# Two-block transformer forward pass with mixed attention, recurrence and expert lookup

A Trainium2 kernel in raw Bass, and a series of changes to it. Each change is traced through the code, then its result is given.

The kernel streams weight pages through a four-slot `ring`: the sync engine loads a page, and from page `SPLIT0` on the ScalarE copies it to `w_hi` as F32R and GpSimd then writes the remainder to `w_lo`. From that page on the TensorE multiplies pages with split activations. Outside the branch stage it accumulates a tile in one of four rotating PSUM banks, and it raises `page_done` on the last matmul of a page; `bank_free` holds a bank until the tile's reader has raised the stage's `_out` semaphore. In the feed-forward up stage the VectorE scales each tile into `up_h`, the ScalarE and the VectorE apply a three-tap convolution in `up_u`, and Silu and a product fill `glu`, which is split into `ff_hi` and `ff_lo` for the down stage. Large SBUF arenas are reused from stage to stage at fixed word offsets. All order between engines comes from explicit semaphore counts and a few barriers.

## The inputs

The reference program's inputs, by name, type and shape:

~~~text
x: float32 [1, 256, 1024]
mem: float32 [1, 256, 1024]
norm1_g: float32 [1, 1024]
w_in: float32 [1, 1024, 6912]
shift_mu: float32 [1, 1792]
decay_w0: float32 [1, 512]
decay_w2: float32 [1, 64, 512]
iclr_a0: float32 [1, 512]
iclr_a2: float32 [1, 64, 512]
gate_g2: float32 [1, 128, 512]
k_k: float32 [1, 512]
k_a: float32 [1, 512]
r_k: float32 [1, 8, 64]
lnx_g: float32 [1, 512]
lnx_b: float32 [1, 512]
vres_v0: float32 [0, 512]
vres_v1: float32 [0, 512, 32]
vres_v2: float32 [0, 32, 512]
sb_q_norm_g: float32 [1, 64]
sb_k_norm_g: float32 [1, 64]
mem_norm_g: float32 [1, 1024]
w_mem_kv: float32 [1, 1024, 1024]
mem_q_norm_g: float32 [1, 128]
mem_k_norm_g: float32 [1, 128]
w_branch: float32 [1, 3, 512, 1024]
w_out: float32 [1, 1024, 1024]
norm2_g: float32 [1, 1024]
w_up: float32 [1, 1024, 5632]
conv_w: float32 [1, 3, 5632]
conv_b: float32 [1, 5632]
w_down: float32 [1, 2816, 1024]
norm1_g_2: float32 [1, 1024]
w_in_2: float32 [1, 1024, 3584]
rec_lb_logits_2: float32 [2, 512]
rec_norm_g_2: float32 [1, 512]
w_out_2: float32 [1, 1024, 1024]
norm2_g_2: float32 [1, 1024]
peer_wq_2: float32 [1, 1024, 2048]
peer_subkeys_2: float32 [1, 8, 2, 128, 128]
peer_u_2: float32 [1, 16384, 1024]
peer_v_2: float32 [1, 16384, 1024]
normf_g_2: float32 [1024]
~~~

## The kernel

This version passes the check below. Parts that the changes do not touch are left out, as marked.

~~~python
import numpy as np
import concourse.bass as bass
from concourse import mybir
F32 = mybir.dt.float32
U32 = mybir.dt.uint32
F32R = mybir.dt.float32r
ALU = mybir.AluOpType
ACT = mybir.ActivationFunctionType
AX = mybir.AxisListType
P = 128
T = 256
D = 1024
KT = D // P
RH, RHD = 8, 64
SH, SHD = 8, 64
MH, MHD = 4, 128
MEM = 256
FF = 2816
FT = FF // P
BH, BHD = 8, 64
GH = 4
NK, TOPK, PH = 128, 16, 8
SLOTS = 4
PAGE = 8 * P
BIG = 3.0e38
DECAY_SCALE = -float(np.exp(-0.5))
N_IN_A, N_SBV, N_MK, N_MV, N_GATE = 26, 4, 4, 4, 24
N_BR, N_OUT, N_UP, N_DOWN = 12, 8, 2 * FT, FT
N_IN2, N_TOK2, N_OUT2, N_WQ = 20, 8, 8, 16
STAGES = ["in_a", "sbv", "mk", "mv", "gate", "branch", "out", "up", "down", "in2", "tok2", "out2", "wq"]
COUNTS = [N_IN_A, N_SBV, N_MK, N_MV, N_GATE, N_BR, N_OUT, N_UP, N_DOWN, N_IN2, N_TOK2, N_OUT2, N_WQ]
PAGE0 = {s: sum(COUNTS[:i]) for i, s in enumerate(STAGES)}
N_PAGES = sum(COUNTS)
SPLIT0 = PAGE0["branch"]
TILED = [s for s in STAGES if s != "branch"]
TILES = {s: 8 if s == "down" else COUNTS[STAGES.index(s)] for s in TILED}
TILE0 = {s: sum(TILES[x] for x in TILED[:i]) for i, s in enumerate(TILED)}
OWNER = [(s, i) for s in TILED for i in range(TILES[s])]
DOWN_END = [PAGE0["down"] + (FT * (j + 1) - 1) // 8 + 1 for j in range(KT)]
VECS = [("mu", 14), ("norm1_g", 8), ("decay_w0", 4), ("iclr_a0", 4), ("k_k", 4), ("k_a", 4), ("r_k", 4),
# ... lines 41 to 43 left out
VCOL = {n: sum(c for _, c in VECS[:i]) for i, (n, _) in enumerate(VECS)}
N_VEC = sum(c for _, c in VECS)
LEVELS = [1, 2, 4, 8, 16, 32, 64]
C_IDENT, C_ONES, C_BLK64, C_INCL, C_STRICT, C_SUFFIX, C_LEVEL = [P * i for i in range(7)]
C_ALIBI = C_LEVEL + P * len(LEVELS)
C_IOTA = C_ALIBI + 2 * T
N_CONST = C_IOTA + TOPK
SQ = {n: i + 1 for i, n in enumerate(["kk", "bonus", "sbq", "sbk", "mq", "mk", "gn_var", "hn"])}
SUM = {n: i + 1 for i, n in enumerate(["kk", "bonus", "sbq", "sbk", "mq", "mk", "gn_mean", "gn_var", "hn"])}
ROOT = {n: i + 1 for i, n in enumerate(["kk", "sbq", "sbk", "mq", "mk", "gn_var", "hn"])}
# ... lines 54 to 71 left out
def build(nc, A):
    sems = {}
    def S(name):
        if name not in sems:
            sems[name] = nc.semaphore(name).__enter__()
        return sems[name]
    def sb(name, shape, dt=F32):
        return nc.sbuf_tensor(name, shape, dt).__enter__()[tuple(slice(None) for _ in shape)]
# ... lines 80 to 84 left out
    ARENA = 41200
    bank = [nc.psum_tensor(f"bank{i}", [P, 512], F32).__enter__() for i in range(8)]
    def room(name, size):
        space = nc.sbuf_tensor(name, [P, size], F32)
        whole = space.__enter__()
        def at(off, *shape):
            n = int(np.prod(shape))
            assert off + n <= size, (name, off, n)
            v = whole[:, off:off + n]
            if len(shape) == 2:
                v = v.rearrange("p (a b) -> p a b", b=shape[1])
            if len(shape) == 3:
                v = v.rearrange("p (a b c) -> p a b c", b=shape[1], c=shape[2])
            if len(shape) == 4:
                v = v.rearrange("p (a b c d) -> p a b c d", b=shape[1], c=shape[2], d=shape[3])
            return v
        return space, at
    space1, at = room("arena_mix", ARENA)
    def two(ap, b):
        return ap.rearrange("p (a b) -> p a b", b=b)
    def cst(c, n=P):
        return const[:, c:c + n]
    ident, ones, blk64 = cst(C_IDENT), cst(C_ONES), cst(C_BLK64)
    def many(ap, n):
        return ap.unsqueeze(1).broadcast_to([ap.shape[0], n, ap.shape[1]])
    def each(ap, n):
        return ap.unsqueeze(2).broadcast_to([ap.shape[0], ap.shape[1], n])
    def V(name, i=0):
        return vec[:, VCOL[name] + i:VCOL[name] + i + 1]
# ... lines 114 to 126 left out
    AR = at(W0 + 11264, 4, 2, 2, P)
# ... lines 128 to 133 left out
    Y = at(W0 + 16664, 4, T)
    free = [W0 + 512 * i for i in range(14)] + [W0 + 17688, W0 + 18200] + [2048 + 512 * i for i in range(6)] \
        + [512 * i for i in range(4)] + [11776 + 8 * T + 512 * i for i in range(6)]
    MT, DD, DT, PP, CT, RB, KA, RK = ([at(free[4 * b + g], 4, P) for g in range(4)] for b in range(8))
    Gs, Us = at(W0 + 18712, 512), at(W0 + 19224, 512)
    Vtok_sq = logw
    norm_at = [(at(W0, KT, T), at(W0 + 2048, T), at(W0 + 9728, T)),
               (at(W0 + 7168, KT, T), at(W0 + 9216, T), at(W0 + 9472, T))]
    xg = at(W0 + 10240, KT, T)
    mem_raw = at(W0 + 4096, KT, T)
    zc = 3 * P
    sbz, sba, sbb = at(W0, 8, zc), at(W0 + 3072, 8, zc), at(W0 + 6144, 8, zc)
    att_z = [at(W0 + 10000 + 512 * i, 2, T) for i in range(2)]
    att_p = [at(W0 + 11024 + 512 * i, 2, T) for i in range(2)]
    att_t = [at(W0 + 12048 + 512 * i, 2, T) for i in range(2)]
    att_m = [at(W0 + 13072 + 8 * i, 2) for i in range(2)]
    att_s = [at(W0 + 13090 + 8 * i, 2) for i in range(2)]
    att_r = [at(W0 + 13110 + 8 * i, 2) for i in range(2)]
    merged = at(W0, KT, T)
    gated = at(W0 + 2048, 2, T)
    inv_at = {"sbq": at(17920, 4, T), "sbk": at(18944, 4, T), "mq": at(19968, 4, T), "mk": Y}
    space1.__exit__(None, None, None)
    w_hi, w_lo = (sb(n, [P, SLOTS, PAGE], F32R) for n in ("w_hi", "w_lo"))
    x_hi, x_lo = (sb(n, [P, KT, T], F32R) for n in ("x_hi", "x_lo"))
    YS_AT = W0 + 13400
    TYPED0 = 2 * SLOTS * PAGE + 2 * KT * T
    def typed(start, names, tiles):
        space = [nc.sbuf_tensor("under_" + names[0], [P, start - TYPED0], F32)] \
            + [nc.sbuf_tensor(n, [P, tiles, T], F32R) for n in names]
        out = [m.__enter__()[tuple(slice(None) for _ in range(d))] for m, d in zip(space, (2, 3, 3))]
        for m in reversed(space):
            m.__exit__(None, None, None)
        return out[1:]
    ys_hi, ys_lo = typed(YS_AT, ("ys_hi", "ys_lo"), 12)
    mg_hi, mg_lo = typed(YS_AT, ("mg_hi", "mg_lo"), KT)
    cat_hi, cat_lo = typed(TYPED0 + 9216, ("cat_hi", "cat_lo"), KT)
    ff_space = [nc.sbuf_tensor(n, [P, FT, T], F32R) for n in ("ff_hi", "ff_lo")]
    ff_hi, ff_lo = (m.__enter__()[:, :, :] for m in ff_space)
    space2, at2 = room("arena_ffn", 8192)
    HU, UU = 3, 6
    up_u = at2(768, UU, T)
    up_h = [bank[5 + i][:, 0:T] for i in range(HU)]
    up_s, glu = bank[4][:, 0:T], at2(2816, 2, T)
    norm_at += [(at2(3328, KT, T), at2(5376, T), at2(5632, T))]
    space2.__exit__(None, None, None)
    for m in reversed(ff_space):
        m.__exit__(None, None, None)
    _, at3 = room("arena_block2", ARENA - 2 * SLOTS * PAGE - 2 * KT * T)
    pj = at3(0, N_IN2, T)
    tok2 = at3(5120, 8, 2, P)
    cat = at3(7168, 8, T)
    bias_h = at3(9216, 8, 2 * T)
    hw = 13312
    hq, hk, hcum, hE, hQ, hK, hf = (at3(hw + 1024 * i, 4, T) for i in range(7))
    hacc = at3(hw + 7168, 2, 4, P)
    hx = at3(hw + 8192, 4, P)
    hmul = at3(hw + 8704, 8, P)
    lbv = at3(hw + 9728, 16)
    AT2 = hw + 9744
    att_z = [att_z, [at3(AT2 + 512 * i, 2, T) for i in range(2)]]
    att_p = [att_p, [at3(AT2 + 1024 + 512 * i, 2, T) for i in range(2)]]
    att_t = [att_t, [at3(AT2 + 2048 + 512 * i, 2, T) for i in range(2)]]
    att_m = [att_m, [at3(AT2 + 3072 + 2 * i, 2) for i in range(2)]]
    att_s = [att_s, [at3(AT2 + 3076 + 2 * i, 2) for i in range(2)]]
    att_r = [att_r, [at3(AT2 + 3080 + 2 * i, 2) for i in range(2)]]
    ATT = {"mem": 0, "moba": 1}
    norm_at += [(at3(20992, KT, T), at3(26140, T), at3(26396, T)), (at3(20992, KT, T), at3(23040, T), at3(23296, T)),
                (at3(20992, KT, T), at3(23040, T), at3(23296, T))]
    rtok = at3(26652, 4)
# ... lines 203 to 216 left out
    UVS = 8
# ... lines 218 to 223 left out
    diag = at3(27652, UVS, P)
    def bank_free(eng, tile):
        if tile >= SLOTS:
            stage, i = OWNER[tile - SLOTS]
            eng.wait_ge(S(stage + "_out"), i + 1)
    def bank_of(stage, i):
        return bank[(TILE0[stage] + i) % SLOTS]
    def done(eng, ins, sem, n):
        ins.then_inc(S(sem), 1)
        eng.wait_ge(S(sem), n)
    def chain(eng, name):
        n = [0]
        def step(ins):
            n[0] += 1
            done(eng, ins, name, n[0])
        return step
    def barrier(eng, k):
        eng.drain().then_inc(S("phase_done"), 1)
        eng.wait_ge(S("phase_done"), 3 * k)
    block = nc.Block().__enter__()
    @block.sync
    def _(sp):
        for half in range(2):
            r = slice(4 * half, 4 * half + 4)
            sp.dma_start(x[:, r, :], A["xT"][:, r, :]).then_inc(S(f"x_in{half}"), 16)
        def load(slot, page, n):
            sp.dma_start(ring[:, slot, :], page).then_inc(S(f"page_in{slot}"), 16)
        for s in range(SLOTS):
            load(s, A["pages"][s], 1)
        for page in range(SLOTS, N_PAGES):
            if page < SPLIT0 + SLOTS:
                sp.wait_ge(S("page_done"), page - SLOTS + 1)
            else:
                sp.wait_ge(S("lo_ready"), page - SLOTS - SPLIT0 + 1)
            load(page % SLOTS, A["pages"][page], 1)
        sp.wait_ge(S("final_out"), 1)
        sp.dma_start(A["out"], hn[:, :, :]).then_inc(S("out_stored"), 16)
        sp.wait_ge(S("out_stored"), 16)
    @block.tensor
    def _(pe):
        mm = nc.tensor.matmul
        def page_ready(page):
            if page >= SPLIT0:
                pe.wait_ge(S("lo_ready"), page - SPLIT0 + 1)
            else:
                pe.wait_ge(S(f"page_in{page % SLOTS}"), 16 * (page // SLOTS + 1))
        def products(page, hi, lo):
            slot = page % SLOTS
            if page < SPLIT0:
                return [(ring[:, slot, :], hi)]
            return [(w_hi[:, slot, :], hi), (w_hi[:, slot, :], lo), (w_lo[:, slot, :], hi)]
        def linear(stage, hi, lo=None, by_token=False, part=None, ready=None):
            first, n = part or (0, TILES[stage])
            for b in range(first, first + n):
                page = PAGE0[stage] + b
                page_ready(page)
                bank_free(pe, TILE0[stage] + b)
                out, ways = bank_of(stage, b), products(page, hi, lo)
                for tt in range(2 if by_token else 1):
                    for k in range(KT):
                        if ready and b == 0:
                            pe.wait_ge(S(ready), k + 1)
                        for n_, (w, y) in enumerate(ways):
                            w, y = w[:, k * P:(k + 1) * P], y[:, k, :]
                            flags = dict(start=k == 0 and n_ == 0, stop=k == KT - 1 and n_ == len(ways) - 1)
                            if by_token:
                                last = mm(out[:, tt * P:(tt + 1) * P], y[:, tt * P:(tt + 1) * P], w, **flags)
                            else:
                                last = mm(out[:, 0:T], w, y, **flags)
                last.then_inc(S("page_done"), 1)
        def down():
            for j in range(KT):
                bank_free(pe, TILE0["down"] + j)
                out = bank_of("down", j)
                for k in range(FT):
                    n = FT * j + k
                    page, at = PAGE0["down"] + n // 8, n % 8
                    if at == 0:
                        page_ready(page)
                    if j == 0:
                        pe.wait_ge(S("ff_split"), k + 1)
                    for n_, (w, y) in enumerate(products(page, ff_hi, ff_lo)):
                        last = mm(out[:, 0:T], w[:, at * P:(at + 1) * P], y[:, k, :], start=k == 0 and n_ == 0,
                                  stop=k == FT - 1 and n_ == 2)
                    if at == 7:
                        last.then_inc(S("page_done"), 1)
        def wide(page0, n, hi, lo=None):
            for k in range(n):
                page_ready(page0 + k)
                ways = products(page0 + k, hi, lo)
                for j in range(KT):
                    for n_, (w, y) in enumerate(ways):
                        last = mm(bank[j][:, 0:T], w[:, j * P:(j + 1) * P], y[:, k, :], start=k == 0 and n_ == 0,
                                  stop=k == n - 1 and n_ == len(ways) - 1)
                last.then_inc(S("page_done"), 1)
        def norm_sum(i):
            for k in range(KT):
                if i < 5:
                    pe.wait_ge(S(f"sq{i}"), k + 1)
                elif k == 0:
                    pe.wait_ge(S("sq5"), 1)
                last = mm(bank[4][:, 0:T], ones, norm_at[i][0][:, k, :], start=k == 0, stop=k == KT - 1)
            last.then_inc(S("norm_sum"), 1)
        def token_scale(i, b):
            for tt in range(2):
                last = nc.tensor.transpose(bank[b][:, tt * P:(tt + 1) * P], norm_at[i][2][:, tt * P:(tt + 1) * P], ident)
            last.then_inc(S("rtok_up"), 1)
        def head_sum(name, mat, src, b0, wait=True):
            if wait:
                pe.wait_ge(S("head_sq"), SQ[name])
            for j in range(2):
                last = mm(bank[b0 + j][:, :], mat, src[:, 2 * j:2 * j + 2, :], start=True, stop=True)
            last.then_inc(S("head_sum"), 1)
        linear("in_a", xg, part=(0, 1), ready="xg_ready")
        pe.wait_ge(S("const_in"), 16)
        norm_sum(0)
# ... lines 340 to 448 left out
        pe.wait_ge(S("y_copied"), 2)
        head_sum("gn_mean", blk64, Y, 4, wait=False)
        head_sum("gn_var", blk64, Vtok_sq, 6)
        barrier(pe, 2)
# ... lines 453 to 472 left out
        for h in range(SH):
# ... lines 474 to 476 left out
            mm(out[:, 0:P], v0, sba[:, h, 0:P], start=True, stop=True)
            mm(out[:, P:T], v0, sba[:, h, P:T], start=True, stop=False)
            mm(out[:, P:T], v1, sba[:, h, T:zc], start=False, stop=True).then_inc(S("sbo_up"), 1)
        pe.wait_ge(S("sbo_taken"), 1)
        def att_score(name, n, hd, q, k, h):
            ft, o = h // (P // hd), (h % (P // hd)) * hd
            for tt in range(2):
                last = mm(bank[4 + h % 2][:, tt * T:(tt + 1) * T], q[o:o + hd, ft, tt * P:(tt + 1) * P], k[o:o + hd, ft, :],
                          start=True, stop=True)
            last.then_inc(S("att_s"), 1)
# ... lines 487 to 495 left out
                att_score(name, n, hd, q, k, h + 2)
            pe.wait_ge(S("att_tc"), HEAD0[name] + h + 1)
            if h >= 1:
                pe.wait_ge(S("att_oc"), HEAD0[name] + h)
            for mt in range(2):
                last = mm(bank[7][o:o + hd, 0:T], v(ft, mt, o), att_t[ATT[name]][h % 2][:, mt, :], start=mt == 0, stop=mt == 1)
            last.then_inc(S("att_o"), 1)
        mem = ("mem", MH, MHD, proj[:, 22:26, :], mk)
        att_score(*mem, 0)
        att_score(*mem, 1)
        linear("gate", hn, part=(20, 4))
        for h in range(MH):
            att_out(*mem, lambda ft, mt, o: mv[:, ft, mt, :], h)
        barrier(pe, 3)
        for n in range(3):
            if n:
                pe.wait_ge(S("branch_taken"), n)
            pe.wait_ge(S("ys_split"), n + 1)
            wide(PAGE0["branch"] + 4 * n, 4, ys_hi[:, 4 * n:4 * n + 4, :], ys_lo[:, 4 * n:4 * n + 4, :])
        pe.wait_ge(S("branch_taken"), 3)
        linear("out", mg_hi, mg_lo)
        linear("up", x_hi, x_lo, part=(0, 1), ready="x2_split")
        norm_sum(2)
        linear("up", x_hi, x_lo, part=(1, N_UP - 1))
        down()
        linear("in2", x_hi, x_lo, part=(0, 1), ready="x3_split")
        norm_sum(3)
        linear("in2", x_hi, x_lo, part=(1, N_IN2 - 1))
        pe.wait_ge(S("norm_inv"), 4)
        token_scale(3, 5)
        for page in range(PAGE0["tok2"], PAGE0["tok2"] + N_TOK2, 2):
            page_ready(page + 1)
            slot, tile = page % SLOTS, TILE0["tok2"] + page - PAGE0["tok2"]
            bank_free(pe, tile + 1)
            ways = [(x_hi, w_hi), (x_lo, w_hi), (x_hi, w_lo)]
            for tt in range(2):
                for k in range(KT):
                    for n_, (y, w) in enumerate(ways):
                        last = mm(bank[(tile + tt) % SLOTS][:, 0:2 * P], y[:, k, tt * P:(tt + 1) * P], w[:, slot:slot + 2, k * P:(k + 1) * P],
                                  start=k == 0 and n_ == 0, stop=k == KT - 1 and n_ == len(ways) - 1)
            last.then_inc(S("page_done"), 2)
        barrier(pe, 4)
        moba = ("moba", BH, BHD, pj[:, 12:16, :], pj[:, 16:20, :])
        att_score(*moba, 0)
        att_score(*moba, 1)
# ... lines 541 to 553 left out
        for h in range(GH):
            out = bank[2 + h // 2]
            c0 = (h % 2) * T
            mm(out[:, c0:c0 + P], tok2[:, 4 + h, 0, :], hacc[:, 0, h, :], start=True, stop=True)
            mm(out[:, c0 + P:c0 + T], tok2[:, 4 + h, 1, :], hacc[:, 1, h, :], start=True, stop=False)
            last = mm(out[:, c0 + P:c0 + T], tok2[:, 4 + h, 0, :], hx[:, h, :], start=False, stop=True)
        last.then_inc(S("h_out"), 1)
        head_sum("hn", ones, hE, 0)
# ... lines 562 to 591 left out
        for tt in range(2):
            y = bank[2 * tt:2 * tt + 2]
            def add(slot, i, start, stop):
                pe.wait_ge(S("diag_ready"), i)
                for j in range(2):
                    last = mm(y[j][:, :], diag[:, slot, :], uv[slot][:, D + j * 512:D + (j + 1) * 512], start=start, stop=stop)
                last.then_inc(S("row_used"), 1)
# ... lines 599 to 613 left out
    def _(act):
        step = chain(act, "act_step")
        A_ = nc.scalar.activation
# ... lines 617 to 622 left out
        def norm_root(i):
            act.wait_ge(S("norm_mean"), i + 1)
            A_(norm_at[i][1], norm_at[i][1], ACT.Sqrt).then_inc(S("norm_root"), 1)
        def norm_tile(i, stage, k, gain):
            act.wait_ge(S(stage + "_out"), k + 1)
            A_(x_hi[:, k, :], x[:, k, :], ACT.Identity, scale=V(gain, k)).then_inc(S(f"x{i}_hi"), 1)
            A_(norm_at[i][0][:, k, :], x[:, k, :], ACT.Square).then_inc(S(f"sq{i}"), 1)
        def take_rtok(col, b):
            act.wait_ge(S("rtok_up"), col + 1)
            A_(rtok[:, 2 * col:2 * col + 2].unsqueeze(2), two(bank[b][:, 0:T], P)[:, :, 0:1], ACT.Copy).then_inc(S("rtok_in"), 1)
        def head_root(name, dst):
            act.wait_ge(S("head_mean"), ROOT[name])
            A_(dst, dst, ACT.Sqrt).then_inc(S("head_root"), 1)
        def high(page):
            act.wait_ge(S(f"page_in{page % SLOTS}"), 16 * (page // SLOTS + 1))
            act.wait_ge(S("page_done"), page - 3)
            A_(w_hi[:, page % SLOTS, :], ring[:, page % SLOTS, :], ACT.Copy).then_inc(S("hi_ready"), 1)
        def high_ahead(page):
            if page >= SPLIT0 and page + 3 < N_PAGES:
                high(page + 3)
        def take(stage, dst, func=ACT.Copy, part=None):
            first, n = part or (0, TILES[stage])
            for b in range(first, first + n):
                page = PAGE0[stage] + b
                high_ahead(page)
                act.wait_ge(S("page_done"), page + 1)
                A_(dst[:, b, :], bank_of(stage, b)[:, 0:T], func).then_inc(S(stage + "_out"), 1)
        def flat(v):
            return v.rearrange("p a b c -> p a (b c)")
        for k in range(KT):
            if k % 4 == 0:
                act.wait_ge(S(f"x_in{k // 4}"), 16)
            A_(norm_at[0][0][:, k, :], x[:, k, :], ACT.Square).then_inc(S("sq0"), 1)
        norm_root(0)
        act.wait_ge(S("mem_in"), 16)
        for k in range(KT):
            A_(norm_at[1][0][:, k, :], mem_raw[:, k, :], ACT.Square).then_inc(S("sq1"), 1)
        norm_root(1)
        act.wait_ge(S("const_in"), 16)
# ... lines 662 to 682 left out
        act.wait_ge(S("exp_to_used"), 1)
        A_(tmp2, cc, ACT.Exp, scale=-1.0).then_inc(S("exp_from"), 1)
        A_(tmp3, logw, ACT.Exp).then_inc(S("exp_before"), 1)
        act.wait_ge(S("fac_ready"), 1)
# ... lines 687 to 705 left out
        for c in range(2):
            act.wait_ge(S("g_up"), c + 1)
            gp = Gs.rearrange("p (f o i) -> p f o i", o=2, i=64)
            A_(gp[:, :, 0, :], two(bank[0][:, 0:T], 64), ACT.Copy, scale=-1.0)
            A_(gp[:, :, 1, :], two(bank[4][:, 0:T], 64), ACT.Copy, scale=-1.0).then_inc(S("g_copied"), 1)
            act.wait_ge(S("u_up"), c + 1)
            A_(Us, bank[1][:, :], ACT.Copy).then_inc(S("u_copied"), 1)
# ... lines 713 to 719 left out
        for half in range(2):
            r = slice(4 * half, 4 * half + 4)
            act.wait_ge(S("sb_negabs"), half + 1)
            step(A_(sba[:, r, :], sba[:, r, :], ACT.Exp))
            A_(sba[:, r, :], sba[:, r, :], ACT.Ln, bias=1.0).then_inc(S("sb_log"), 1)
        take("gate", gates, ACT.Sigmoid, part=(8, 4))
        take("gate", gates, ACT.Sigmoid, part=(12, 4))
        act.wait_ge(S("sb_logit"), 1)
        A_(sba[:, :, :], sba[:, :, :], ACT.Exp).then_inc(S("sb_exp"), 1)
        take("gate", gates, ACT.Sigmoid, part=(16, 4))
        for ft in range(4):
            act.wait_ge(S("sbo_up"), 2 * ft + 2)
            last = A_(ys[:, 4 + ft, :], bank[4 + ft][:, 0:T], ACT.Copy)
        last.then_inc(S("sbo_taken"), 1)
        def att_exp(name, h):
            act.wait_ge(S("att_z"), HEAD0[name] + h + 1)
            for tt in range(2):
                last = A_(att_p[ATT[name]][h % 2][:, tt, :], att_z[ATT[name]][h % 2][:, tt, :], ACT.Exp, bias=att_m[ATT[name]][h % 2][:, tt:tt + 1],
                          accum_out=att_s[ATT[name]][h % 2][:, tt:tt + 1])
            last.then_inc(S("att_e"), 1)
        def att_take(name, hd, dst, h):
            ft, o = h // (P // hd), (h % (P // hd)) * hd
            act.wait_ge(S("att_t"), HEAD0[name] + h + 1)
            A_(att_t[ATT[name]][h % 2], two(bank[6][:, :], T), ACT.Copy).then_inc(S("att_tc"), 1)
            act.wait_ge(S("att_o"), HEAD0[name] + h + 1)
            A_(dst[o:o + hd, ft, :], bank[7][o:o + hd, 0:T], ACT.Copy).then_inc(S("att_oc"), 1)
        att_exp("mem", 0)
        take("gate", gates, ACT.Sigmoid, part=(20, 4))
        for h in range(MH):
            if h + 1 < MH:
                att_exp("mem", h + 1)
            att_take("mem", MHD, ys[:, 8:12, :], h)
        barrier(act, 3)
        for page in range(SPLIT0, SPLIT0 + 3):
            high(page)
        for page in range(PAGE0["branch"], PAGE0["out"]):
            high_ahead(page)
        for j in range(KT):
            high_ahead(PAGE0["out"] + j)
            if j:
                norm_tile(2, "out", j - 1, "norm2_g")
        norm_tile(2, "out", KT - 1, "norm2_g")
        high_ahead(PAGE0["up"])
        norm_root(2)
        def up_centre(b):
            act.wait_ge(S("up_out"), b + 1)
            if b >= UU:
                act.wait_ge(S("glu_done"), (b - UU) // 2 + 1)
            A_(up_u[:, b % UU, :], up_h[b % HU], ACT.Identity, bias=V("conv_b", b), scale=V("conv_w2", b))\
                .then_inc(S("conv_centre"), 1)
        def up_gate(p):
            act.wait_ge(S("conv_done"), 2 * p + 1)
            if p >= 1:
                act.wait_ge(S("glu_done"), p)
            A_(up_s, up_u[:, 2 * p % UU, :], ACT.Silu).then_inc(S("glu_sig"), 1)
        def up_high(p):
            act.wait_ge(S("glu_done"), p + 1)
            A_(ff_hi[:, p, :], glu[:, p % 2, :], ACT.Copy).then_inc(S("ff_high"), 1)
        for b in range(N_UP):
            if b:
                high_ahead(PAGE0["up"] + b)
            up_centre(b)
            if b % 2 and b >= 3:
                up_high((b - 3) // 2)
            if b % 2:
                up_gate((b - 1) // 2)
        high_ahead(PAGE0["down"])
        up_high(FT - 1)
        for page in range(PAGE0["down"] + 1, PAGE0["in2"]):
            high_ahead(page)
            for j in range(KT):
                if DOWN_END[j] == page - 1:
                    norm_tile(3, "down", j, "norm1_g_2")
        for j in range(KT):
            if DOWN_END[j] >= PAGE0["in2"] - 1:
                norm_tile(3, "down", j, "norm1_g_2")
        high_ahead(PAGE0["in2"])
        norm_root(3)
        for b in range(1, 12):
            high_ahead(PAGE0["in2"] + b)
        act.wait_ge(S("in2_out"), 12)
        act.wait_ge(S("lb_diff"), 1)
# ... lines 802 to 805 left out
        for b in range(12, N_IN2):
            high_ahead(PAGE0["in2"] + b)
        take_rtok(0, 5)
        act.wait_ge(S("rtok_in"), 1)
        for i in range(N_TOK2):
            page, tt = PAGE0["tok2"] + i, i % 2
            high_ahead(page)
            act.wait_ge(S("page_done"), page + 2 - tt)
            A_(tok2[:, i - tt:i - tt + 2, tt, :], two(bank_of("tok2", i)[:, 0:2 * P], P), ACT.Copy, scale=rtok[:, tt:tt + 1])\
                .then_inc(S("tok2_out"), 1)
        act.wait_ge(S("h_f"), 1)
# ... lines 817 to 836 left out
        def take_wq(b):
            if b:
                high_ahead(PAGE0["wq"] + b)
            act.wait_ge(S("page_done"), PAGE0["wq"] + b + 1)
            A_(qp[:, b, :], bank_of("wq", b)[:, 0:T], ACT.Copy).then_inc(S("wq_out"), 1)
        take_wq(0)
        take_wq(1)
# ... lines 844 to 860 left out
        def soft_exp(j):
            act.wait_ge(S("soft_in"), j + 1)
            A_(soft[:, j, :], soft[:, j, :], ACT.Exp, accum_out=rsum[:, j:j + 1]).then_inc(S("soft_exp"), 1)
# ... lines 864 to 879 left out
    def _(dve):
# ... lines 881 to 885 left out
        def norm_mean(i):
            dve.wait_ge(S("norm_sum"), i + 1)
            ts(norm_at[i][1], bank[4][:, 0:T], 1.0 / D, 1e-6, ALU.mult, ALU.add).then_inc(S("norm_mean"), 1)
        def norm_inv(i):
            dve.wait_ge(S("norm_root"), i + 1)
            done(dve, v.reciprocal(norm_at[i][2], norm_at[i][1]), "norm_inv", i + 1)
        def norm_apply(i, src, gain, dst, out_sem="norm_out"):
            for k in range(KT):
                last = stt(dst[:, k, :], src[:, k, :], V(gain, k), norm_at[i][2], ALU.mult, ALU.mult)
            last.then_inc(S(out_sem), 1)
        def norm_low(i, k, gain):
            dve.wait_ge(S(f"x{i}_hi"), k + 1)
            stt(x_lo[:, k, :], x[:, k, :], V(gain, k), x_hi[:, k, :].bitcast(F32), ALU.mult, ALU.subtract)\
                .then_inc(S(f"x{i}_split"), 1)
        def take(stage, i, b, dst):
            dve.wait_ge(S("page_done"), PAGE0[stage] + b + 1)
            tt_(dst[:, b, :], bank_of(stage, b)[:, 0:T], norm_at[i][2], ALU.mult).then_inc(S(stage + "_out"), 1)
        def split(src, hi, lo):
            step(v.tensor_copy(hi, src))
            return tt_(lo, src, hi.bitcast(F32), ALU.subtract)
        def head_inv(name, src, sq, root, b0, scale, eps):
            tt_(sq, src, src, ALU.mult).then_inc(S("head_sq"), 1)
            head_mean(name, root, b0, scale, eps)
            head_recip(name, root)
        def head_mean(name, root, b0, scale, eps):
            dve.wait_ge(S("head_sum"), SUM[name])
            for j in range(2):
                last = ts(root[:, 2 * j:2 * j + 2, :], two(bank[b0 + j][:, :], T), scale, eps, ALU.mult, ALU.add)
            last.then_inc(S("head_mean"), 1)
        def head_recip(name, root):
            dve.wait_ge(S("head_root"), ROOT[name])
            step(v.reciprocal(root, root))
        dve.wait_ge(S("vec_in"), 16)
        for k in range(KT):
            if k % 4 == 0:
                dve.wait_ge(S(f"x_in{k // 4}"), 16)
            ts(xg[:, k, :], x[:, k, :], V("norm1_g", k), None, ALU.mult).then_inc(S("xg_ready"), 1)
        norm_mean(0)
        norm_inv(0)
# ... lines 925 to 1066 left out
        dve.wait_ge(S("sbc_taken"), SH)
        ts(sba[:, :, :], sba[:, :, :], 0.0, None, ALU.min).then_inc(S("sb_logit"), 1)
        dve.wait_ge(S("sb_exp"), 1)
        tt_(sba[:, :, 0:P], sba[:, :, 0:P], strict8(8), ALU.mult)
        tt_(sba[:, :, T:zc], sba[:, :, T:zc], strict8(8), ALU.mult).then_inc(S("sb_attn"), 1)
        def att_logits(name, scale, bias, h):
            z, m = att_z[ATT[name]][h % 2], att_m[ATT[name]][h % 2]
            dve.wait_ge(S("att_s"), HEAD0[name] + h + 1)
            src = two(bank[4 + h % 2][:, :], T)
            if bias is None:
                step(ts(z, src, scale, None, ALU.mult))
            else:
                step(stt(z, src, scale, two(bias[:, h, :], T), ALU.mult, ALU.add))
            step(v.reduce_max(m, z, AX.X))
            ts(m, m, -1.0, None, ALU.mult).then_inc(S("att_z"), 1)
        def att_share(name, h):
            dve.wait_ge(S("att_e"), HEAD0[name] + h + 1)
            step(v.reciprocal(att_r[ATT[name]][h % 2], att_s[ATT[name]][h % 2]))
            tt_(att_p[ATT[name]][h % 2], att_p[ATT[name]][h % 2], each(att_r[ATT[name]][h % 2], T), ALU.mult).then_inc(S("att_p"), 1)
        att_logits("mem", MHD ** -0.5, None, 0)
        for h in range(MH):
            if h + 1 < MH:
                att_logits("mem", MHD ** -0.5, None, h + 1)
            att_share("mem", h)
        barrier(dve, 3)
        for n in range(3):
            r = slice(4 * n, 4 * n + 4)
            step(v.tensor_copy(ys_hi[:, r, :], ys[:, r, :]))
            tt_(ys_lo[:, r, :], ys[:, r, :], ys_hi[:, r, :].bitcast(F32), ALU.subtract).then_inc(S("ys_split"), 1)
        for n in range(3):
            dve.wait_ge(S("page_done"), PAGE0["branch"] + 4 * (n + 1))
            for j in range(KT):
                if n == 0:
# ... lines 1100 to 1103 left out
            done(dve, last, "branch_read", n + 1)
            if n:
                last = tt_(merged, merged, gates[:, 8 * n:8 * n + 8, :], ALU.add)
            else:
                last = dve.drain()
            if n == 2:
                step(last)
                last = split(merged, mg_hi, mg_lo)
            done(dve, last, "branch_taken", n + 1)
        def add_tile(i, stage, j, gain):
            dve.wait_ge(S("page_done"), DOWN_END[j] if stage == "down" else PAGE0[stage] + j + 1)
            tt_(x[:, j, :], bank_of(stage, j)[:, 0:T], x[:, j, :], ALU.add).then_inc(S(stage + "_out"), 1)
            norm_low(i, j, gain)
        for j in range(KT):
            add_tile(2, "out", j, "norm2_g")
        norm_mean(2)
        norm_inv(2)
        def up_take(b):
            dve.wait_ge(S("page_done"), PAGE0["up"] + b + 1)
            if b >= HU:
                dve.wait_ge(S("conv_centre"), b - HU + 1)
            tt_(up_h[b % HU], bank_of("up", b)[:, 0:T], norm_at[2][2], ALU.mult).then_inc(S("up_out"), 1)
        def up_taps(b):
            u, h = up_u[:, b % UU, :], up_h[b % HU]
            dve.wait_ge(S("conv_centre"), b + 1)
            dve.wait_ge(S("up_out"), b + 1)
            stt(u[:, 1:T], h[:, 0:T - 1], V("conv_w1", b), u[:, 1:T], ALU.mult, ALU.add).then_inc(S("conv_tap"), 1)
            dve.wait_ge(S("conv_tap"), b + 1)
            stt(u[:, 2:T], h[:, 0:T - 2], V("conv_w0", b), u[:, 2:T], ALU.mult, ALU.add).then_inc(S("conv_done"), 1)
        def up_glu(p):
            dve.wait_ge(S("glu_sig"), p + 1)
            dve.wait_ge(S("conv_done"), 2 * p + 2)
            if p >= 2:
                dve.wait_ge(S("ff_split"), p - 1)
            tt_(glu[:, p % 2, :], up_s, up_u[:, (2 * p + 1) % UU, :], ALU.mult).then_inc(S("glu_done"), 1)
        def up_low(p):
            dve.wait_ge(S("ff_high"), p + 1)
            dve.wait_ge(S("glu_done"), p + 1)
            tt_(ff_lo[:, p, :], glu[:, p % 2, :], ff_hi[:, p, :].bitcast(F32), ALU.subtract).then_inc(S("ff_split"), 1)
        for b in range(N_UP + 1):
            if b < N_UP:
                up_take(b)
            if b:
                up_taps(b - 1)
            if b >= 3 and b % 2:
                up_glu((b - 3) // 2)
            if b >= 4 and b % 2 == 0:
                up_low((b - 4) // 2)
        up_glu(FT - 1)
        up_low(FT - 1)
        for j in range(KT):
            add_tile(3, "down", j, "norm1_g_2")
        norm_mean(3)
        norm_inv(3)
        for b in range(N_IN2):
            take("in2", 3, b, pj)
            if 4 <= b < 4 + BH:
                ts(bias_h[:, b - 4, :], cst(C_ALIBI, 2 * T), 2.0 ** (-8.0 * (b - 3) / BH), None, ALU.mult)
            if b == 0:
                tt_(lbv[:, 0:4], vec[:, VCOL["lb0"]:VCOL["lb0"] + 4], vec[:, VCOL["lb1"]:VCOL["lb1"] + 4], ALU.subtract)\
# ... lines 1164 to 1179 left out
        def level_diff(lv):
            half = (LEVELS + [P])[lv - 1]
            cb = hcum.rearrange("p h (b c) -> p (h b) c", c=2 * half)
            eb = hE.rearrange("p h (b c) -> p (h b) c", c=2 * half)
            step(tt_(eb, cb, cb[:, :, half - 1:half].broadcast_to([P, cb.shape[1], 2 * half]), ALU.subtract))
            stt(hE, hE, -1.0, hE, ALU.mult, ALU.min).then_inc(S("h_diff"), 1)
# ... lines 1186 to 1229 left out
        def rank(j):
# ... lines 1231 to 1254 left out
            step(v.max_index(pos_u[:, 8:16], sel_v[:, 8:16], work))
            ts(soft[:, j, :], sel_v, sel_v[:, 0:1], None, ALU.subtract).then_inc(S("soft_in"), 1)
            ts(place_u[:, 0, :], pos_u, 4, None, ALU.logical_shift_right)
            step(ts(place_u[:, 1, :], pos_u, 15, None, ALU.bitwise_and))
# ... lines 1259 to 1292 left out
        step(last)
        tt_(norm_at[5][0], x, x, ALU.mult).then_inc(S("sq5"), 1)
        norm_mean(5)
        norm_inv(5)
        norm_apply(5, x, "normf_g", hn, "final_out")
    @block.gpsimd
    def _(pool):
        def low(n):
            slot = (SPLIT0 + n) % SLOTS
            pool.wait_ge(S("hi_ready"), n + 1)
            nc.gpsimd.tensor_tensor(w_lo[:, slot, :], ring[:, slot, :], w_hi[:, slot, :].bitcast(F32), ALU.subtract)\
                .then_inc(S("lo_ready"), 1)
        def gather(n):
            slot, tt, m = n % UVS, n // P, n % P
            if n % TOPK == 0:
                pool.wait_ge(S("rows_ready"), n // TOPK + 1)
            if slot >= UVS - 3 and n < UVS:
                pool.wait_ge(S("score_up"), 4 if slot == UVS - 3 else 8)
            if n >= UVS:
                pool.wait_ge(S("row_used"), n - UVS + 1)
            nc.gpsimd.indirect_dma_start(out=uv[slot], out_offset=None, in_=A["experts"],
                                         in_offset=bass.IndirectOffsetOnAxis(ap=eidx[:, tt, m:m + 1], axis=0))\
                .then_inc(S(f"row_in{slot}"), 16)
        split_pages = N_PAGES - SPLIT0
        early = UVS - 2
# ... lines 1318 to 1325 left out
def kernel(**inputs):
# ... lines 1327 to 1329 left out
    def feat(m):
        r, f = m.shape
        return np.ascontiguousarray(m.reshape(r, f // P, P).transpose(2, 1, 0))
    def cols(m):
        i, o = m.shape
        return m.reshape(i // P, P, o // P, P).transpose(2, 1, 0, 3).reshape(o // P, P, i)
    def rows(m):
        return m.reshape(m.shape[0] // P, P, m.shape[1])
# ... lines 1338 to 1349 left out
    def vcol(m):
        return m.reshape(-1, P).T
    def pairs(m):
        t = m.reshape(2, FT, P).transpose(1, 0, 2).reshape(2 * FT, P)
        return t.T
    lb = a["rec_lb_logits_2"]
    vec = np.concatenate([
        vcol(a["shift_mu"]), vcol(a["norm1_g"]), vcol(a["decay_w0"]), vcol(a["iclr_a0"]), vcol(a["k_k"]), vcol(a["k_a"]),
        vcol(a["r_k"]), vcol(a["lnx_g"]), vcol(a["lnx_b"]), vcol(np.tile(a["sb_q_norm_g"][0], 2)),
        vcol(np.tile(a["sb_k_norm_g"][0], 2)), vcol(a["mem_norm_g"]), vcol(a["mem_q_norm_g"]), vcol(a["mem_k_norm_g"]),
# ... lines 1360 to 1370 left out
    for name, arr in dram.items():
        arr = np.ascontiguousarray(arr)
        arrays[f"in_{name}"] = arr
        args[name] = nc.dram_tensor(f"in_{name}", arr.shape, mybir.dt.from_np(arr.dtype), kind="ExternalInput").ap()
    args["out"] = nc.dram_tensor("out_T", (P, KT, T), F32, kind="ExternalOutput").ap()
# ... lines 1376 to 1380 left out
~~~

## The check

Each version is built for the chip and then run in the instruction-level simulator with its race detector on. The run must end, and the outputs must be finite and agree with the reference within bounds. A version can fail by a data race (a PSUM bank conflict among them), a semaphore race, a deadlock, NaN or inf, wrong values, a read of memory that it has not written, or a refusal by the build. The simulator fills memory that was never written with NaN and refuses most reads of bytes that still belong to an earlier tile.

## Change 1, to the kernel above

~~~diff
--- before.py
+++ after.py
@@ -171,9 +171,7 @@
     ff_hi, ff_lo = (m.__enter__()[:, :, :] for m in ff_space)
     space2, at2 = room("arena_ffn", 8192)
     HU, UU = 3, 6
-    up_u = at2(768, UU, T)
-    up_h = [bank[5 + i][:, 0:T] for i in range(HU)]
-    up_s, glu = bank[4][:, 0:T], at2(2816, 2, T)
+    up_h, up_u, up_s, glu = at2(0, HU, T), at2(768, UU, T), at2(2304, 2, T), at2(2816, 2, T)
     norm_at += [(at2(3328, KT, T), at2(5376, T), at2(5632, T))]
     space2.__exit__(None, None, None)
     for m in reversed(ff_space):
@@ -765,13 +763,13 @@
             act.wait_ge(S("up_out"), b + 1)
             if b >= UU:
                 act.wait_ge(S("glu_done"), (b - UU) // 2 + 1)
-            A_(up_u[:, b % UU, :], up_h[b % HU], ACT.Identity, bias=V("conv_b", b), scale=V("conv_w2", b))\
+            A_(up_u[:, b % UU, :], up_h[:, b % HU, :], ACT.Identity, bias=V("conv_b", b), scale=V("conv_w2", b))\
                 .then_inc(S("conv_centre"), 1)
         def up_gate(p):
             act.wait_ge(S("conv_done"), 2 * p + 1)
-            if p >= 1:
-                act.wait_ge(S("glu_done"), p)
-            A_(up_s, up_u[:, 2 * p % UU, :], ACT.Silu).then_inc(S("glu_sig"), 1)
+            if p >= 2:
+                act.wait_ge(S("glu_done"), p - 1)
+            A_(up_s[:, p % 2, :], up_u[:, 2 * p % UU, :], ACT.Silu).then_inc(S("glu_sig"), 1)
         def up_high(p):
             act.wait_ge(S("glu_done"), p + 1)
             A_(ff_hi[:, p, :], glu[:, p % 2, :], ACT.Copy).then_inc(S("ff_high"), 1)
@@ -1122,9 +1120,9 @@
             dve.wait_ge(S("page_done"), PAGE0["up"] + b + 1)
             if b >= HU:
                 dve.wait_ge(S("conv_centre"), b - HU + 1)
-            tt_(up_h[b % HU], bank_of("up", b)[:, 0:T], norm_at[2][2], ALU.mult).then_inc(S("up_out"), 1)
+            tt_(up_h[:, b % HU, :], bank_of("up", b)[:, 0:T], norm_at[2][2], ALU.mult).then_inc(S("up_out"), 1)
         def up_taps(b):
-            u, h = up_u[:, b % UU, :], up_h[b % HU]
+            u, h = up_u[:, b % UU, :], up_h[:, b % HU, :]
             dve.wait_ge(S("conv_centre"), b + 1)
             dve.wait_ge(S("up_out"), b + 1)
             stt(u[:, 1:T], h[:, 0:T - 1], V("conv_w1", b), u[:, 1:T], ALU.mult, ALU.add).then_inc(S("conv_tap"), 1)
@@ -1135,7 +1133,7 @@
             dve.wait_ge(S("conv_done"), 2 * p + 2)
             if p >= 2:
                 dve.wait_ge(S("ff_split"), p - 1)
-            tt_(glu[:, p % 2, :], up_s, up_u[:, (2 * p + 1) % UU, :], ALU.mult).then_inc(S("glu_done"), 1)
+            tt_(glu[:, p % 2, :], up_s[:, p % 2, :], up_u[:, (2 * p + 1) % UU, :], ALU.mult).then_inc(S("glu_done"), 1)
         def up_low(p):
             dve.wait_ge(S("ff_high"), p + 1)
             dve.wait_ge(S("glu_done"), p + 1)
~~~

The change moves `up_h` and `up_s` from PSUM banks into `arena_ffn`, gives `up_s` two slots, and makes `up_gate` wait for `glu_done` one step later. Two things are to be checked: whether `up_glu` has finished reading an `up_s` slot before `up_gate` rewrites it, and whether the ranges of `up_h` and `up_s` in `arena_ffn` hold no bytes that are live during the up stage.

`up_gate(p)` writes `up_s[:, p % 2, :]`, whose former content is read by `up_glu(p - 2)`. `glu_done` rises once per `up_glu`, so call p - 2 brings it to p - 1, the value that `act.wait_ge(S("glu_done"), p - 1)` asks for. At p = 2 that is 1; p = 0 and p = 1 write the two slots for the first time. `up_glu(p)` itself waits for `glu_sig` at p + 1. Each slot is read before it is rewritten.

In words of `arena_ffn`, `up_h` takes 0 to 767, `up_u` 768 to 2303, `up_s` 2304 to 2815, `glu` 2816 to 3327 and `norm_at[2]` 3328 to 5887. `ff_hi` and `ff_lo` are still open when the arena is allocated, so they lie outside it. `up_take(0)` waits for `page_done` at `PAGE0["up"] + 1`, raised behind every `out` matmul, so `mg_hi` and `mg_lo` are already consumed. Later, `up_take(b)` waits for `conv_centre` at b - 2, after `up_centre(b - 3)` has read the slot. No live bytes are overwritten.

Verdict: it passes the check.

Result: the version passed the check.

## Change 2, to the kernel above

~~~diff
--- before.py
+++ after.py
@@ -154,7 +154,8 @@
     inv_at = {"sbq": at(17920, 4, T), "sbk": at(18944, 4, T), "mq": at(19968, 4, T), "mk": Y}
     space1.__exit__(None, None, None)
     w_hi, w_lo = (sb(n, [P, SLOTS, PAGE], F32R) for n in ("w_hi", "w_lo"))
-    x_hi, x_lo = (sb(n, [P, KT, T], F32R) for n in ("x_hi", "x_lo"))
+    x_both = sb("x_both", [P, KT, 2 * T], F32R)
+    x_hi, x_lo = x_both[:, :, 0:T], x_both[:, :, T:2 * T]
     YS_AT = W0 + 13400
     TYPED0 = 2 * SLOTS * PAGE + 2 * KT * T
     def typed(start, names, tiles):
@@ -173,6 +174,7 @@
     HU, UU = 3, 6
     up_u = at2(768, UU, T)
     up_h = [bank[5 + i][:, 0:T] for i in range(HU)]
+    up_l = at2(0, T)
     up_s, glu = bank[4][:, 0:T], at2(2816, 2, T)
     norm_at += [(at2(3328, KT, T), at2(5376, T), at2(5632, T))]
     space2.__exit__(None, None, None)
@@ -290,6 +292,19 @@
                                 last = mm(out[:, tt * P:(tt + 1) * P], y[:, tt * P:(tt + 1) * P], w, **flags)
                             else:
                                 last = mm(out[:, 0:T], w, y, **flags)
+                last.then_inc(S("page_done"), 1)
+        def up_linear(part, ready=None):
+            for b in range(part[0], part[0] + part[1]):
+                page = PAGE0["up"] + b
+                page_ready(page)
+                bank_free(pe, TILE0["up"] + b)
+                out, slot = bank_of("up", b), page % SLOTS
+                for k in range(KT):
+                    if ready and b == 0:
+                        pe.wait_ge(S(ready), k + 1)
+                    at = slice(k * P, (k + 1) * P)
+                    mm(out[:, :], w_hi[:, slot, at], x_both[:, k, :], start=k == 0, stop=False)
+                    last = mm(out[:, 0:T], w_lo[:, slot, at], x_hi[:, k, :], start=False, stop=k == KT - 1)
                 last.then_inc(S("page_done"), 1)
         def down():
             for j in range(KT):
@@ -514,9 +529,9 @@
             wide(PAGE0["branch"] + 4 * n, 4, ys_hi[:, 4 * n:4 * n + 4, :], ys_lo[:, 4 * n:4 * n + 4, :])
         pe.wait_ge(S("branch_taken"), 3)
         linear("out", mg_hi, mg_lo)
-        linear("up", x_hi, x_lo, part=(0, 1), ready="x2_split")
+        up_linear((0, 1), ready="x2_split")
         norm_sum(2)
-        linear("up", x_hi, x_lo, part=(1, N_UP - 1))
+        up_linear((1, N_UP - 1))
         down()
         linear("in2", x_hi, x_lo, part=(0, 1), ready="x3_split")
         norm_sum(3)
@@ -1122,7 +1137,12 @@
             dve.wait_ge(S("page_done"), PAGE0["up"] + b + 1)
             if b >= HU:
                 dve.wait_ge(S("conv_centre"), b - HU + 1)
-            tt_(up_h[b % HU], bank_of("up", b)[:, 0:T], norm_at[2][2], ALU.mult).then_inc(S("up_out"), 1)
+            if b:
+                dve.wait_ge(S("up_out"), b)
+            tt_(up_h[b % HU], bank_of("up", b)[:, 0:T], norm_at[2][2], ALU.mult)
+            tt_(up_l, bank_of("up", b)[:, T:2 * T], norm_at[2][2], ALU.mult).then_inc(S("up_parts"), 1)
+            dve.wait_ge(S("up_parts"), b + 1)
+            tt_(up_h[b % HU], up_h[b % HU], up_l, ALU.add).then_inc(S("up_out"), 1)
         def up_taps(b):
             u, h = up_u[:, b % UU, :], up_h[b % HU]
             dve.wait_ge(S("conv_centre"), b + 1)
~~~

The change packs `x_hi` and `x_lo` into `x_both`, computes the up stage with `up_linear` on a full bank, and adds the two halves in `up_take`. Two things are to be checked: whether the `start` and `stop` flags in `up_linear` accumulate each half over all `k`, and whether `up_parts` and `up_out` order every write and read of `up_l` and `up_h`.

For each `k`, `up_linear` issues `w_hi` times the 512 columns of `x_both` into the whole bank, then `w_lo` times `x_hi` into columns `0:T`. Only the first matmul, at `k == 0`, has `start` set; it clears the bank's written-bits and writes both halves. After it, `0:T` gets 15 accumulations and `T:2T` gets 7. No matmul with `stop` set writes the second half, but the Trainium skill's page "PSUM — Partial Sum Buffer" says that flag has no effect on hardware. Matmuls complete in program order, so `page_done` on the last one covers both sums.

`up_l` takes words 0 to 255 of `arena_ffn`, which no other buffer of the stage uses. Both multiplies precede `dve.wait_ge(S("up_parts"), b + 1)`, so the add reads finished data. `up_out` rises on the add, and `dve.wait_ge(S("up_out"), b)` keeps `up_l` until the add of b - 1 has read it. That add stands behind both taps of b - 3 on the VectorE's FIFO queue, and `conv_centre` at b - 2 covers `up_centre(b - 3)`, so the `up_h` slot is free. `bank_free` waits on `up_out` too, after both halves are read.

Verdict: it passes the check.

Result: the version passed the check.

## Change 3, to the kernel above

~~~diff
--- before.py
+++ after.py
@@ -154,7 +154,8 @@
     inv_at = {"sbq": at(17920, 4, T), "sbk": at(18944, 4, T), "mq": at(19968, 4, T), "mk": Y}
     space1.__exit__(None, None, None)
     w_hi, w_lo = (sb(n, [P, SLOTS, PAGE], F32R) for n in ("w_hi", "w_lo"))
-    x_hi, x_lo = (sb(n, [P, KT, T], F32R) for n in ("x_hi", "x_lo"))
+    x_both = sb("x_both", [P, KT, 2 * T], F32R)
+    x_hi, x_lo = x_both[:, :, 0:T], x_both[:, :, T:2 * T]
     YS_AT = W0 + 13400
     TYPED0 = 2 * SLOTS * PAGE + 2 * KT * T
     def typed(start, names, tiles):
~~~

The change allocates `x_hi` and `x_lo` as the two column halves of each row of one tensor, `x_both`, instead of as two tensors. Two things are to be checked: whether `x_both` occupies the space that `TYPED0` assumes, so later buffers keep their addresses, and whether every use of `x_hi` and `x_lo`, including `.bitcast(F32)` and matmul slices, addresses the intended elements with the new row step.

`x_both` has 8 x 512 = 4096 words per partition, and two tensors of 8 x 256 have 2 x 2048 = 4096. It is allocated straight after `w_hi` and `w_lo`, which take 2 x 4 x 1024 = 8192 words. The total is 12288, the value of `TYPED0 = 2 * SLOTS * PAGE + 2 * KT * T`. `typed` places its tensors by `start - TYPED0`, and `arena_block2` subtracts the same 12288 from `ARENA`, so every later buffer keeps its address.

`x_hi[:, k, :]` is now words 512k to 512k + 255 of a partition, and `x_lo[:, k, :]` is 512k + 256 to 512k + 511: disjoint, each one contiguous run. `norm_tile` and `norm_low` write exactly these rows. `.bitcast(F32)` acts on one `k` row and keeps 4-byte elements. `linear` takes `y[:, k, :]`, and the `tok2` loop takes `y[:, k, tt * P:(tt + 1) * P]`, 128 words inside one half. Each of these indexes `k` before the columns, so the row step of 512 enters through the view. The `x2_hi` and `x2_split` counts order the same element sets.

Verdict: it passes the check.

Result: the version passed the check.
